# A change to a kernel

A Trainium2 kernel in raw Bass. Each change is traced through the code before it is run; then its result is given, and at the end why.

## The inputs

From the reference program:

~~~python
D_MODEL = 1024
BATCH = 1
SEQ = 2048
DEPTH = 1
DEC_BATCH = 8
DEC_SEQ = 8
PAST_LEN = 16384
PAGE_SIZE = 128
N_MEM = 256
MIX_WIDTH = 2 * D_MODEL
ML_WIDTH = D_MODEL
ML_HEADS = 4
ML_HEAD_DIM = ML_WIDTH // ML_HEADS
CONV_CH = D_MODEL // 2
CONV_K = 3
XA_WIDTH = D_MODEL // 2
XA_HEADS = 4
XA_HEAD_DIM = XA_WIDTH // XA_HEADS
CHUNK = 64
EPS = 1e-6
IN_SIZES = [ML_WIDTH] * 5 + [ML_HEADS, ML_HEADS] + [CONV_CH] * 4 + [XA_WIDTH] * 2
IN_COLS = sum(IN_SIZES)
kernel_name = "hybrid_mlstm_shortconv_memxattn_step"
_drawn_inputs = setup_inputs
def setup_inputs(seed: int = 0) -> dict:
    key = jax.random.key(seed)
    ks = jax.random.split(key, 20)
    nrm = jax.random.normal
    f32 = jnp.float32
    x_prompt = nrm(ks[0], (BATCH, SEQ, D_MODEL), f32)
    x_sample = nrm(ks[1], (DEC_BATCH, DEC_SEQ, D_MODEL), f32)
    state_mlstm_C = 0.05 * nrm(ks[2], (DEPTH, DEC_BATCH, ML_HEADS, ML_HEAD_DIM, ML_HEAD_DIM), f32)
    state_mlstm_n = 0.5 * nrm(ks[3], (DEPTH, DEC_BATCH, ML_HEADS, ML_HEAD_DIM), f32)
    state_mlstm_m = jax.random.uniform(ks[4], (DEPTH, DEC_BATCH, ML_HEADS), f32, 0.0, 4.0)
    state_conv = 0.5 * nrm(ks[5], (DEPTH, DEC_BATCH, CONV_K - 1, CONV_CH), f32)
    cache_mem_k = nrm(ks[6], (DEPTH, DEC_BATCH, N_MEM, XA_HEADS, XA_HEAD_DIM), f32)
    cache_mem_v = nrm(ks[7], (DEPTH, DEC_BATCH, N_MEM, XA_HEADS, XA_HEAD_DIM), f32)
    mem_prompt = nrm(ks[8], (BATCH, N_MEM, D_MODEL), f32)
    g_norm = 1.0 + 0.05 * nrm(ks[9], (DEPTH, D_MODEL), f32)
    w_in = nrm(ks[10], (DEPTH, D_MODEL, IN_COLS), f32) * D_MODEL ** -0.5
    forget_bias = jnp.tile(jnp.linspace(3.0, 6.0, ML_HEADS, dtype=f32), (DEPTH, 1))
    b_if = jnp.concatenate([0.1 * nrm(ks[11], (DEPTH, ML_HEADS), f32),
                            forget_bias + 0.1 * nrm(ks[12], (DEPTH, ML_HEADS), f32)], axis=-1)
    g_head = 1.0 + 0.05 * nrm(ks[13], (DEPTH, ML_WIDTH), f32)
    conv_w = nrm(ks[14], (DEPTH, CONV_K, CONV_CH), f32) * CONV_K ** -0.5
    conv_b = 0.02 * nrm(ks[15], (DEPTH, CONV_CH), f32)
    g_mem = 1.0 + 0.05 * nrm(ks[16], (DEPTH, D_MODEL), f32)
    w_mem_kv = nrm(ks[17], (DEPTH, D_MODEL, 2 * XA_WIDTH), f32) * D_MODEL ** -0.5
    w_out = nrm(ks[18], (DEPTH, MIX_WIDTH, D_MODEL), f32) * MIX_WIDTH ** -0.5
    g_final = 1.0 + 0.05 * nrm(ks[19], (D_MODEL,), f32)
    return {"x_prompt": x_prompt, "x_sample": x_sample,
            "state_mlstm_C": state_mlstm_C, "state_mlstm_n": state_mlstm_n,
            "state_mlstm_m": state_mlstm_m, "state_conv": state_conv,
            "cache_mem_k": cache_mem_k, "cache_mem_v": cache_mem_v,
            "mem_prompt": mem_prompt,
            "g_norm": g_norm, "w_in": w_in, "b_if": b_if, "g_head": g_head,
            "conv_w": conv_w, "conv_b": conv_b, "g_mem": g_mem, "w_mem_kv": w_mem_kv,
            "w_out": w_out, "g_final": g_final}
def setup_inputs(seed=0):
    import zlib
    import numpy as np
    out = dict(_drawn_inputs(seed))
    spreads = {}
    factors = {'g_head': 2.912, 'conv_b': 8.0, 'cache_mem_k': 3.737, 'cache_mem_v': 2.917}
    for name, (base, spread) in spreads.items():
        noise = np.random.default_rng([zlib.crc32(name.encode()), seed]).standard_normal(out[name].shape)
        drawn = base * np.exp(spread * noise) if base else spread * noise
        out[name] = __import__('jax').numpy.asarray(drawn.astype(out[name].dtype))
    for name, factor in factors.items():
        out[name] = (out[name] * factor).astype(out[name].dtype)
    return out
~~~

## The kernel

This version passes the check below. Parts that the changes do not touch are left out, as marked.

~~~python
from contextlib import ExitStack
import concourse.bass as bass
from concourse import mybir
F32 = mybir.dt.float32
F32R = mybir.dt.float32r
ALU = mybir.AluOpType
ACT = mybir.ActivationFunctionType
AX = mybir.AxisListType
P = 128
D = 1024
KD = D // P
T = 2048
DB, DT = 8, 8
TS = DB * DT
TT = T + TS
NT = T // P
H = 4
HD = 256
# ... lines 19 to 27 left out
KM = 8
WORK_PARTS = [(0, 1024), (1024, 1536), (1536, 2048)]
class Semaphores:
    def __init__(self, nc):
        self.nc, self.made, self.phase = nc, {}, 0
    def __getitem__(self, name):
        if name not in self.made:
            self.made[name] = self.nc.alloc_semaphore(f"{name}_{self.phase}")
# ... lines 36 to 41 left out
def wait(eng, sem, value):
    if isinstance(value, int) and value <= 0:
        return
    eng.wait_ge(sem, value)
def layer(nc, x_prompt, x_sample, st_C, st_n, st_m, st_conv, mem_k, mem_v, mem_prompt,
# ... lines 47 to 50 left out
    with ctx:
        S = Semaphores(nc)
# ... lines 53 to 55 left out
        def sb(c, name, shape, dt=F32, side="left"):
            return c.enter_context(nc.sbuf_tensor(name, shape, dt, side=side))
        w = dict(
            qk=dram("scr_qk", (16, P, TT)), xa=dram("scr_xa", (8, P, TT)), vo=dram("scr_vo", (16, P, TT)), z=dram("scr_z", (8, P, TT)),
# ... lines 60 to 65 left out
        bank = [ctx.enter_context(nc.psum_tensor(f"bank{i}", [P, 512], F32)) for i in range(8)]
        ident = sb(ctx, "ident", [P, P])
        columns = gate_columns(lambda *a: sb(ctx, *a))
        raw = sb(ctx, "raw", [P, KD, 512])
        work = sb(ctx, "work", [P, 2120])
        with ExitStack() as c:
            xf = sb(c, "xf", [P, 7, 4, HALF])
        with ExitStack() as c:
# ... lines 74 to 79 stand in the diff
            xh = sb(c01, "xh", [P, 7, 4, HALF], F32R)
            xl = sb(c01, "xl", [P, 7, 4, HALF], F32R)
            with ExitStack() as c:
                prep(nc, S, lambda *a: sb(c, *a), bank, ident, w, xf, xh, xl, raw, work, x_prompt, x_sample,
                     g_norm, mem_prompt, g_mem, w_mem_kv, w_in, mk_prompt, mv_prompt)
            with ExitStack() as c:
                project(nc, S, lambda *a: sb(c, *a), bank, ident, w, xf, convw, wstage, xh, xl, raw, work, columns, late, x_prompt, x_sample,
                        g_norm, w_in, w_out, b_if, g_head, conv_w, conv_b, st_conv, st_m, conv_prompt, conv_sample,
                        m_prompt, m_sample)
        S.phase_done()
        area = sb(ctx, "area", [P, AREA])
        nT = sb(ctx, "nT", [P, 2, DB * H])
        mask, smask = sb(ctx, "mask", [P, P]), sb(ctx, "smask", [P, 4 * DT])
        with ExitStack() as c:
# ... lines 94 to 104 stand in the diff
                sg=sb("sg", [P, 3, 2, H]))
def qk_tiles(raw):
    return raw.ap().rearrange("p k n -> p (k n)").rearrange("p (s f t) -> p s f t", s=2, f=16)
def late_weights(raw):
    return raw.ap().rearrange("p (k a) n -> p k (a n)", a=2)
# ... lines 110 to 123 left out
    at = a - PASS * s
# ... lines 125 to 133 left out
def prep(nc, S, sb, bank, ident, w, xf, xh, xl, raw, work, x_prompt, x_sample, g_norm, mem_prompt, g_mem,
# ... lines 135 to 141 left out
    sq = sb("sq", [P, D])
# ... lines 143 to 199 left out
    def _(act):
# ... lines 201 to 223 left out
        for i in range(4):
            act.wait_ge(S["kv_copied"], i + 1)
            st, kv = i // 2, i % 2
# ... lines 227 to 264 left out
    def _(pe):
        pe.wait_ge(S["ident_ready"], 1)
        done = [0]
# ... lines 268 to 314 left out
    at = FIRST_COLUMN[kind] + 2 * P * i
    return [(slice(0, 2 * P), rows[:, :, at:at + 2 * P])]
class Chain:
    def __init__(self, eng, sem, base=0):
        self.eng, self.sem, self.base, self.n = eng, sem, base, 0
# ... lines 320 to 365 left out
def project(nc, S, sb, bank, ident, w, xf, convw, wstage, xh, xl, raw, work, columns, late, x_prompt, x_sample, g_norm, w_in, w_out, b_if,
# ... lines 367 to 426 left out
        s, at = q // UNITS_A_PASS, place(q) - after
# ... lines 428 to 431 left out
        to, at = {"qk": (w["qk"], 2 * i), "v": (w["vo"], 2 * i), "o": (w["vo"], 8 + 2 * i), "z": (w["z"], 2 * i),
                  "qx": (w["xa"], 2 * i), "zx": (w["xa"], 4 + 2 * i), "cv": (w["yc"], i)}[kind]
# ... lines 434 to 445 left out
    def _(sp):
# ... lines 447 to 459 left out
        def store(q):
            if q < 0 or JOBS[q][1] == "gate":
                return
            kind, p = JOBS[q][1], CN.pair[q] % 2
            for n in stored_rows(kind)[::-1]:
                if kind in ("z", "zx"):
                    sp.wait_ge(S["post"], CN.posted[q][0] + 2 - n)
                elif kind == "cv":
                    sp.wait_ge(S["post"], CN.posted[q][0] + 1)
                else:
                    sp.wait_ge(S["out_dve"], 3 * CN.pair[q] + (2 if n else 3))
                    if n:
                        sp.wait_ge(S["out_pool"], CN.pair[q] + 1)
                sp.dma_start(dest(q, n), stage[:, p, n, :]).then_inc(late if q == N - 1 else S[f"stored{p}{n}"], 16)
# ... lines 474 to 576 left out
    def _(pool):
# ... lines 578 to 596 left out
        def add(q):
            if JOBS[q][1] == "gate":
                return
            r = CN.pair[q]
            pool.wait_ge(S["snap"], 4 * r + 4)
            before_write(pool, q, 1)
            pool.tensor_tensor(outputs(q)[1][1], snap[:, 3, :], snap[:, 1, :], ALU.add).then_inc(S["out_pool"], 1)
# ... lines 604 to 620 left out
        def sums(q):
# ... lines 622 to 624 left out
            done = sum(len(pieces(x + 1, i)) for x in range(s + 1) for i in range(6))
# ... lines 626 to 725 left out
    def _(act):
# ... lines 727 to 830 left out
        def squares(q):
# ... lines 832 to 839 left out
            done = turned_before(s, i)
# ... lines 841 to 876 left out
    def _(dve):
# ... lines 878 to 890 left out
        def evacuate(q, i):
# ... lines 892 to 896 left out
            out, src, add, n = {3: (c11, h, 0, 0), 5: (c12, g, 2, 1), 6: (c21, h, 3, 0)}[i]
# ... lines 898 to 1058 left out
        dve.memset(columns["sg"][:, 0:2], 0.0).then_inc(S["gate_set"], 1)
        dve.memset(columns["sg"][:, 2:3], 1.0).then_inc(S["gate_set"], 1)
# ... lines 1061 to 1076 left out
TILES = NT + 1
SAMPLE_JOBS = {7: 0, 11: 1}
AREA = 8200
def tile_slots(area):
    br = [area[:, at:at + 1024].rearrange("p (a h t) -> p a h t", a=2, h=H) for at in (0, 4096)]
    vo = area[:, 1024:3072].rearrange("p (f t) -> p f t", f=16)
    z = area[:, 3072:4096].rearrange("p (f t) -> p f t", f=8)
    v1 = [area[:, at:at + 1028].rearrange("p (h e) -> p h e", h=H) for at in (5120, 6148)]
    return br, vo, z, v1, area[:, 7176:8200]
def load_gates(sp, w, br, t, sem):
    c = slice(t * P, (t + 1) * P)
    sp.dma_start(br[t % 2][:, 0, :, :], w["negr"][:, c].partition_broadcast(P)).then_inc(sem, 16)
# ... lines 1089 to 1095 stand in the diff
    kraw = raw.ap().rearrange("p (b a) d -> p b a d", a=2)
    late_h, late_l = sb("x_wx_h", [P, 4, D], F32R), sb("x_wx_l", [P, 4, D], F32R)
    conv_h, conv_l = convw[:, 0], convw[:, 1]
    wxh, wxl = ([*(c[:, k, :] for k in range(4)), *(a[:, k, :] for k in range(4))]
                for c, a in ((conv_h, late_h), (conv_l, late_l)))
# ... lines 1101 to 1106 stand in the diff
    pr = four(area[:, 0:1024])
    pT = area[:, 1024:2048].rearrange("p (h s t) -> p h s t", h=H, s=2)
    mv = area[:, 2048:3072].rearrange("p (s e) -> p s e", s=2)
    xq = (xq0, four(area[:, 3072:3584]))
    xz = (four(area[:, 3584:4096]), four(area[:, 4096:4608]))
    yc = (yc0, four(area[:, 4608:5120]))
    xst = four(area[:, 5120:5632])
# ... lines 1114 to 1122 stand in the diff
        if t in SAMPLE_JOBS:
            jobs.append(("s", SAMPLE_JOBS[t]))
        jobs.append(("t", t))
    at = {job: n for n, job in enumerate(jobs)}
    s_at = [at["s", 0], at["s", 1]]
    def due(t):
        if t + 1 >= NT:
            return []
        return list(range(at["t", t] + 1, at["t", t + 1] + 1))
    WM_FIRST = 10
# ... lines 1133 to 1136 left out
    def width(t):
        return P if t < NT else TS
# ... lines 1139 to 1141 left out
    def _(sp):
# ... lines 1143 to 1150 left out
        def load_c(t):
            if 0 < t < TILES:
                wait(sp, S["cv_split"], t - 1)
                sp.dma_start(yc[t % 2][:, :, 0:width(t)], w["yc"][:, :, cols(t)].rearrange("f p t -> p f t")).then_inc(S[f"yc_loaded{t % 2}"], 16)
        def load_x(t):
            if t < TILES:
                wait(sp, S[f"acc_stored{t % 2}"], 16 * (t // 2))
                src = tile_rows(x_rows, t) if t < NT else x_smp
# ... lines 1159 to 1165 stand in the diff
        load_c(1)
        load_x(0)
        load_x(1)
        load_z(1)
        load_q(2)
        sp.dma_start(nrow[:, :], st_n[0].rearrange("b h d -> (b h) d")).then_inc(S["s_n_loaded"], 16)
        for t in range(TILES):
# ... lines 1173 to 1178 stand in the diff
            if t >= 1:
                store(t - 1)
                load_x(t + 1)
            if t == WM_FIRST:
                sp.wait_ge(S["s_K_turned"], 2 * DB)
                for a in range(2):
                    sp.dma_start(qk_tiles(raw)[:, a, :, :],
# ... lines 1186 to 1203 stand in the diff
        pool.memset(smask[:, :], 0.0).then_inc(S["mask_zero"], 1)
        pool.wait_ge(S["mask_zero"], 2)
        pool.affine_select(out=mask[:, :], in_=mask[:, :], compare_op=ALU.is_ge, fill=MASKED, base=0,
                           pattern=[[1, P]], channel_multiplier=-1).then_inc(S["mask_ready"], 1)
        pool.affine_select(out=smask[:, :], in_=smask[:, :], compare_op=ALU.is_ge, fill=MASKED, base=0,
                           pattern=[[32, 4], [1, DT]], channel_multiplier=-1).then_inc(S["mask_ready"], 1)
        pool.wait_ge(S["mask_ready"], 2)
        pool.affine_select(out=smask[:, :], in_=smask[:, :], compare_op=ALU.is_ge, fill=MASKED, base=0,
                           pattern=[[-32, 4], [0, DT]], channel_multiplier=1).then_inc(S["mask_ready"], 1)
        pool.wait_ge(S["mask_ready"], 3)
        for b in range(DB):
# ... lines 1215 to 1220 left out
            pool.dma_start(kraw[:, b % 4, :, :], mem_k[0, b].rearrange("(a s) h d -> s a (h d)", s=P)).then_inc(S[f"s_K_loaded{b % 4}"], 16)
            pool.dma_start(V[:, b, :, :], mem_v[0, b].rearrange("(a s) h d -> s a (h d)", s=P)).then_inc(S[f"s_V_loaded{b // 4}"], 16)
# ... lines 1223 to 1353 left out
    def _(act):
        def wx_high(k):
            act.activation(wxh[k], late_weights(raw)[:, k - 4, :], ACT.Copy).then_inc(S["wx_high"], 1)
        def conv_high(t):
            if t < TILES:
                wait(act, S[f"yc_loaded{t % 2}"], 16 * ((t + 1) // 2))
                wait(act, S["cv_used"], t)
                act.activation(yh[:, 0:4, 0:width(t)], yc[t % 2][:, :, 0:width(t)], ACT.Copy).then_inc(S["cv_high"], 1)
        def xa_high(t):
# ... lines 1363 to 1367 left out
            act.activation(yh[:, 4:8, 0:width(t)], xst[:, :, :] if t < NT else sy[:, :, :], ACT.Copy).then_inc(S["xa_high"], 1)
        def exps(n):
# ... lines 1370 to 1373 left out
            for g in range(4):
                act.activation(pr[:, g, :], bank[SCORE[g // 2]][:, (g % 2) * NM:(g % 2 + 1) * NM], ACT.Exp,
                               bias=nb[:, g:g + 1], scale=XA_SCALE, accum_out=sums[:, g:g + 1]).then_inc(S["exp_ready"], 1)
        def p_back(n):
            wait(act, S["pv_summed"], sum(k == "t" for k, _ in jobs[:n]))
            wait(act, S["s_pv_summed"], sum(k == "s" for k, _ in jobs[:n]))
            for i in range(2):
                act.wait_ge(S["p_turned"], 2 * n + i + 1)
                act.activation(pT[:, 2 * i:2 * i + 2, :, :],
                               bank[TURN[i]].ap().rearrange("p (h s t) -> p h s t", h=2, s=2), ACT.Copy).then_inc(S["pT_ready"], 1)
        def key_back(b, half):
            if 0 <= b < DB:
                act.wait_ge(S["s_K_turned"], 2 * b + half + 1)
                act.activation(KT[:, b, 2 * half:2 * half + 2, :], bank[SPARE].ap().rearrange("p (h s) -> p h s", h=2),
                               ACT.Copy).then_inc(S["s_KT_ready"], 1)
        def wm_high(k):
# ... lines 1390 to 1397 stand in the diff
        wx_high(5)
        wx_high(6)
        p_back(0)
# ... lines 1401 to 1403 left out
        for t in range(TILES):
# ... lines 1405 to 1409 left out
            for n in todo:
# ... lines 1411 to 1415 left out
                else:
# ... lines 1417 to 1419 left out
                    act.activation(pvs.rearrange("p j e -> p (j e)"), bank[PV][:, :], ACT.Copy).then_inc(S["s_pv_copied"], 1)
                    key_back(t - 1, 1)
            if not todo:
                key_back(t - 1, 1)
            if t == 0:
# ... lines 1425 to 1433 stand in the diff
        def wx_low(k):
            dve.wait_ge(S["wx_high"], k - 3)
            dve.tensor_tensor(wxl[k], late_weights(raw)[:, k - 4, :], wxh[k].bitcast(F32), ALU.subtract).then_inc(S["wx_low"], 1)
# ... lines 1437 to 1443 stand in the diff
                dve.wait_ge(S["cv_high"], t + 1)
                dve.tensor_tensor(yl[:, 0:4, 0:width(t)], yc[t % 2][:, :, 0:width(t)], yh[:, 0:4, 0:width(t)].bitcast(F32),
                                  ALU.subtract).then_inc(S["cv_split"], 1)
# ... lines 1447 to 1451 left out
        def largest(n):
# ... lines 1453 to 1459 left out
            dve.tensor_scalar(nb[:, :], mx[:, :], -XA_SCALE, None, ALU.mult).then_inc(S["nb_ready"], 1)
        def normalise(n):
# ... lines 1462 to 1466 left out
            for g in range(4):
                dve.tensor_scalar(pr[:, g, :], pr[:, g, :], rsum[:, g:g + 1], None, ALU.mult).then_inc(S["p_ready"], 1)
        def gate(t):
# ... lines 1470 to 1472 left out
            dve.scalar_tensor_tensor(xst[:, :, :], bank[PV].ap().rearrange("p (h t) -> p h t", h=H), 0.5,
                                     xz[t % 2], ALU.mult, ALU.mult).then_inc(S["xa_gated"], 1)
        def gate_samples(i):
            dve.wait_ge(S["s_pv_turned"], i + 1)
            for j in range(4):
                c = slice((4 * i + j) * DT, (4 * i + j + 1) * DT)
                dve.scalar_tensor_tensor(sy[:, :, c], bank[SPARE].ap().rearrange("p (j h x) -> p j h x", j=4, h=H)[:, j, :, 0:DT],
                                         0.5, sxa[:, 4:8, c], ALU.mult, ALU.mult).then_inc(S["s_gated"], 1)
        def add(t):
            r = slice(0, width(t))
            dve.wait_ge(S[f"x_loaded{t % 2}"], 16 * (t // 2 + 1))
            for n in range(2):
                c = slice(512 * n, 512 * (n + 1))
                dve.wait_ge(S["out_summed"], 2 * t + n + 1)
                dve.tensor_tensor(res[r, t % 2, c], res[r, t % 2, c], bank[OUT[n]][r, :], ALU.add).then_inc(S["res_added"], 1)
# ... lines 1488 to 1492 left out
        wx_low(6)
        conv_low(1)
        largest(1)
# ... lines 1496 to 1502 stand in the diff
            xa_low(t)
            if t:
                conv_low(t + 1)
            todo = due(t)
            for n in todo:
                largest(n + 1)
# ... lines 1509 to 1517 stand in the diff
def front_of(t):
# ... lines 1519 to 1525 stand in the diff
    ACC = 3
    UNIT_LOADS = 12
    qk = qk_tiles(raw)
    gc, wsc, emc, wcb = (columns[x] for x in ("gc", "wsc", "emc", "wcb"))
    br, vo, z, v1, th0 = tile_slots(area)
    th = [th0, wide[:, 0:1024]]
# ... lines 1532 to 1535 left out
    acc = wide[:, 3072:6144].rearrange("p (a e) -> p a e", a=ACC)
    junk = wide[:, 6144:7168]
    sq, sz, sbr = (wide[:, at:at + 128].rearrange("p (r d x) -> p r d x", r=2, d=2) for at in (7168, 7296, 7424))
# ... lines 1539 to 1546 left out
    sC = sb("m_s_C", [P, 2, 4, 2, HE])
    sv = sb("m_s_v", [P, 2, 4, HE])
    so = sb("m_s_o", [P, 2, HD])
    svo_wide, svo_last = wide[:, 7808:8192], sb("m_s_vo", [P, P])
    svo = [*(svo_wide[:, a * P:(a + 1) * P] for a in range(3)), svo_last[:, :]]
    skp = sb("m_s_kp", [P, 2, 2, P])
    snm, sW, ssw = (wide[:, at:at + SG] for at in (7552, 7584, 7616))
    sqs = wide[:, 7648:7712].rearrange("p (d x) -> p d x", d=2)
    sgc, swsc, semc = (columns["sg"][:, n] for n in range(3))
# ... lines 1556 to 1561 left out
    def width(t):
        return P if t < NT else TS
    def unit(u):
        return u // 4, u % 4
    def updates_before(t):
        return 8 * t + 8 * sum(back_of(x) is not None for x in range(t))
    def vo_bank(t, g):
# ... lines 1569 to 1574 stand in the diff
            if t >= NT:
                return
            p, c = t % 2, slice(t * P, (t + 1) * P)
            if t >= 2:
                sp.wait_ge(S["st_summed"], t - 1)
# ... lines 1580 to 1586 stand in the diff
                sp.wait_ge(S["vo_turned"], 4 * t)
                load_rows(sp, w, "vo", vo, t, S["vo_loaded"])
        def gates(t):
            if 0 < t < NT:
                sp.wait_ge(S["y_split"], 2 * t)
                load_rows(sp, w, "z", z, t, S["z_loaded"])
        def residual(s):
# ... lines 1594 to 1621 stand in the diff
            for d in range(2):
# ... lines 1623 to 1631 stand in the diff
        for t in range(NT):
            early(t + 2)
            residual(t)
            if back_of(t - 1) is not None:
# ... lines 1636 to 1645 stand in the diff
        sp.dma_start(n_prompt[0, 0].rearrange("h (a p) -> p h a", p=P), C[:, :, :, HD]).then_inc(S["state_stored"], 16)
        store_unit(UNITS - 1)
        sp.wait_ge(S["s_n_out"], 1)
# ... lines 1649 to 1653 left out
    def _(pool):
        def ahead(t):
            if t >= NT:
                return
# ... lines 1658 to 1664 stand in the diff
            for h in range(H if t else 0):
                wait(pool, S["num_summed"], 4 * (t - 1) + h + 1 if t >= 2 else 0)
                pool.tensor_tensor(qs[:, 2 * h:2 * h + 2, :], qk[:, p, 2 * h:2 * h + 2, :],
                                   br[p][:, 1, h, :].unsqueeze(1).broadcast_to([P, 2, P]),
                                   ALU.mult).then_inc(S["qs_ready"], 1)
        def ahead_unit(u):
            p = u % 2
            pool.wait_ge(S[f"unit_loaded{p}"], 16 * UNIT_LOADS * (u // 2 + 1))
            wait(pool, S["s_w_ready"], u)
            pool.tensor_tensor(snm[:, :], sbr[:, p, 0, :], smask[:, :], ALU.add).then_inc(S["s_nm_ready"], 1)
            wait(pool, S["s_num_summed"], u)
            pool.tensor_tensor(sqs[:, :, :], sq[:, p, :, :], sbr[:, p, 1, :].unsqueeze(1).broadcast_to([P, 2, SG]),
                               ALU.mult).then_inc(S["s_qs_ready"], 1)
        steps = [0]
        def power(ready, value, ss, ms, out, scale, done):
            pool.wait_ge(S[ready], value)
            pool.tensor_scalar(ms, ss, scale, EPS, ALU.mult, ALU.add).then_inc(S["pool_step"], 1)
            steps[0] += 1
            pool.wait_ge(S["pool_step"], steps[0])
            n = out.shape[1]
            pool.tensor_tensor(out, ms, half[:, 0:n], ALU.pow).then_inc(S[done], 1)
        def out_norm(t):
# ... lines 1687 to 1692 stand in the diff
            ahead(t + 1)
            power("squares_ready", 4 * t + 4, ssq[:, :], msq[:, :], rinv[:, :], 0.25 / HD, "rinv_ready")
            if back_of(t) is not None:
                power("s_squared", back_of(t) + 1, sssq[:, :], smsq[:, :], srinv[:, :], 0.25 / HD, "s_rinv_ready")
# ... lines 1697 to 1703 left out
    def _(pe):
# ... lines 1705 to 1737 left out
        def update(t, j):
            wait(pe, S["C_updated"], updates_before(t) + j - 1)
            if j == 1:
                wait(pe, S["s_y_out"], 2 * units_before(t))
                if back_of(t) is not None:
                    pe.wait_ge(S["s_t1_ready"], back_of(t) + 1)
                    pe.wait_ge(S["s_den_copied"], back_of(t) + 1)
# ... lines 1745 to 1768 left out
        def turn_vo(t, a):
# ... lines 1770 to 1776 left out
            for i in range(8 * a, 8 * a + 8):
                b = vo_bank(t, i // 4)
                m = pe.transpose(bank[b][:, (i % 4) * P:(i % 4 + 1) * P], vo[:, i, :], ident[:, :])
                if i % 4 == 3:
                    m.then_inc(S["vo_turned"], 1)
        def unit_turn_vo(u):
            pe.wait_ge(S[f"unit_loaded{u % 2}"], 16 * UNIT_LOADS * (u // 2 + 1))
            pe.wait_ge(S["v_ready"], 2 * (2 * u + 1) + 2)
            for a in range(4):
                m = pe.transpose(bank[3][:, a * P:(a + 1) * P], svo[a], ident[:, :])
            m.then_inc(S["s_vo_turned"], 1)
        def turn_y(t):
            pe.wait_ge(S["y_ready"], 4 * t + 4)
# ... lines 1790 to 1797 left out
        def turn_n():
            pe.wait_ge(S["s_n_kept"], UNITS)
            pe.wait_ge(S["s_y_out"], 2 * UNITS)
            for d in range(2):
                m = pe.transpose(bank[SPARE][:DB * H, d * P:(d + 1) * P], nT[:, d, :], ident[:, :])
            m.then_inc(S["s_n_back"], 1)
        def unit_front(t, u):
            p = u % 2
            pe.wait_ge(S[f"unit_loaded{p}"], 16 * UNIT_LOADS * (u // 2 + 1))
            wait(pe, S["C_updated"], updates_before(t + 1))
            wait(pe, S["s_y_out"], 2 * units_before(t))
            for d in range(2):
                pe.transpose(bank[SPARE][:, d * P:(d + 1) * P], skp[:, p, d, :], ident[:, :])
            for d in range(2):
                m = pe.matmul(bank[SPARE][:, 2 * P:2 * P + SG], skp[:, p, d, :], sq[:, p, d, :], start=(d == 0), stop=(d == 1),
# ... lines 1813 to 1829 left out
        def unit_turn_y(t, u):
# ... lines 1831 to 1834 left out
            m.then_inc(S["s_y_turned"], 1)
# ... lines 1836 to 1873 left out
    def _(act):
# ... lines 1875 to 1880 left out
        def keys(t):
# ... lines 1882 to 1884 left out
            for h in range(H):
                act.wait_ge(S["k_turned"], 2 * t + h // 2 + 1)
                act.activation(kw[:, h, :], bank[1 + h // 2][:, (h % 2) * HD:(h % 2 + 1) * HD], ACT.Copy,
                               scale=wsc[:, h, t:t + 1]).then_inc(S["kw_ready"], 1)
        def squares(t):
# ... lines 1890 to 1892 left out
            for h in range(H):
                act.wait_ge(S["t1_ready"], 4 * t + h + 1)
                wait(act, S["squares_ready"], 4 * t + h)
                act.activation(junk[:, 0:HD], th[p][:, h * HD:(h + 1) * HD], ACT.Square,
                               scale=rden[:, h:h + 1], accum_out=ssq[:, h:h + 1]).then_inc(S["squares_ready"], 1)
        def out_square(s):
            r = slice(0, width(OUTS[s]))
            act.wait_ge(S["res_added"], 2 * s + 2)
            act.activation(junk[r, :], acc[r, s % ACC, :], ACT.Square, accum_out=oss[r, s:s + 1]).then_inc(S["out_squared"], 1)
        def vo_back(t):
            if t >= NT:
                return
            p = t % 2
            wait(act, S["dC_summed"], updates_before(t - 2) + 8 if t >= 2 else 0)
            for a in range(2):
                act.wait_ge(S["vo_turned"], 4 * t + a + 1)
                act.activation(v1[p][:, 2 * a:2 * a + 2, 0:HD], bank[vo_bank(t, a)].ap().rearrange("p (h e) -> p h e", h=2),
                               ACT.Copy).then_inc(S["v_ready"], 1)
            wait(act, S["y_turned"], 2 * (t - 1))
            for a in range(2):
                act.wait_ge(S["vo_turned"], 4 * t + a + 3)
                act.activation(th[p][:, 512 * a:512 * (a + 1)], bank[vo_bank(t, 2 + a)][:, :], ACT.Tanh,
                               scale=0.5).then_inc(S["th_ready"], 1)
        def unit_vo_back(u):
            p = u % 2
            act.wait_ge(S["s_vo_turned"], u + 1)
            if u == 0:
                act.wait_ge(S["s_cleared"], 1)
            wait(act, S["s_y_turned"], u - 1)
            for j in range(4):
                rows = slice(32 * j, 32 * j + DT)
                act.activation(sv[rows, p, j, 0:HD], bank[3][rows, 0:HD], ACT.Copy).then_inc(S["s_v_ready"], 1)
            act.activation(so[:, p, :], bank[3][:, HD:2 * HD], ACT.Tanh, scale=0.5).then_inc(S["s_vo_ready"], 1)
        def y_high(t):
            wait(act, S["out_summed"], 2 * t if t < NT - 1 else 2 * (NT - 1))
            for i in range(2):
                act.wait_ge(S["y_gated"], 2 * t + i + 1)
                act.activation(yh[:, 4 * i:4 * i + 4, :], z[:, 4 * i:4 * i + 4, :], ACT.Copy).then_inc(S["y_high"], 1)
        def store(s):
            t = OUTS[s]
            act.wait_ge(S["out_ready"], s + 1)
            dst = tile_rows(y_prompt[0], t) if t < NT else y_sample.rearrange("b t d -> (b t) d")
            act.dma_start(dst, acc[0:width(t), s % ACC, :]).then_inc(S[f"y_stored{s % ACC}"], 16)
        def unit_front(u):
# ... lines 1937 to 1943 left out
            act.activation(skw[:, :, :], bank[SPARE][:, 0:2 * P].rearrange("p (d x) -> p d x", d=2), ACT.Copy,
                           scale=swsc[:, i, h:h + 1]).then_inc(S["s_kw_ready"], 1)
# ... lines 1946 to 1955 left out
        for t in range(NT):
            u = back_of(t)
            weights(t + 1)
            if t >= 2:
                out_square(t - 2)
                act.wait_ge(S["out_squared"], t - 1)
# ... lines 1962 to 1974 left out
            if t >= 2:
                store(t - 2)
        act.wait_ge(S["s_y_out"], 2 * UNITS)
# ... lines 1978 to 1987 stand in the diff
    def _(dve):
        for tile in (skp.ap(), svo_wide, svo_last[:, :]):
            dve.memset(tile, 0.0).then_inc(S["s_padded"], 1)
        for p in range(2):
            dve.memset(v1[p][:, :, HD:HE], 1.0).then_inc(S["ones"], 1)
# ... lines 1993 to 1995 left out
        def score_weights(t):
# ... lines 1997 to 2001 left out
            dve.scalar_tensor_tensor(sw[:, :, :], bank[0].ap().rearrange("p (h t) -> p h t", h=H), K_SCALE, nm,
                                     ALU.mult, ALU.mult).then_inc(S["sw_ready"], 1)
        def add(s):
            r = slice(0, width(OUTS[s]))
            dve.wait_ge(S[f"acc_loaded{s % ACC}"], 16 * (s // ACC + 1))
            for n in range(2):
                c = slice(512 * n, 512 * (n + 1))
                dve.wait_ge(S["out_summed"], 2 * s + n + 1)
                dve.tensor_tensor(acc[r, s % ACC, c], acc[r, s % ACC, c], bank[OUT[n]][r, :], ALU.add).then_inc(S["res_added"], 1)
        def final_norm(s):
            r = slice(0, width(OUTS[s]))
            if s == 0:
                dve.wait_ge(S["gf_loaded"], 16)
            dve.wait_ge(S["out_rstd"], s + 1)
            dve.scalar_tensor_tensor(acc[r, s % ACC, :], acc[r, s % ACC, :], ors[r, s:s + 1], gf[r, :],
                                     ALU.mult, ALU.mult).then_inc(S["out_ready"], 1)
        def y_gate(t):
            wait(dve, S["z_loaded"], 16 * t)
            for i in range(2):
                zi = z[:, 4 * i:4 * i + 4, :]
                dve.wait_ge(S["y_turned"], 2 * t + i + 1)
                dve.tensor_tensor(zi, bank[3 + i].ap().rearrange("p (f t) -> p f t", f=4), zi,
                                  ALU.mult).then_inc(S["y_gated"], 1)
# ... lines 2025 to 2029 left out
        def first_half(t):
            p = t % 2
            dve.wait_ge(S["th_ready"], 2 * t + 2)
            for h in range(H):
# ... lines 2034 to 2036 left out
                dve.scalar_tensor_tensor(o, o, 1.0, bank[1 + h][:, 0:HD], ALU.add, ALU.mult).then_inc(S["t1_ready"], 1)
# ... lines 2038 to 2044 left out
        def update(t, j):
# ... lines 2046 to 2055 left out
            dve.scalar_tensor_tensor(c, c, decay, bank[DC[j % 2]][:, 0:HE], ALU.mult, ALU.add).then_inc(S["C_updated"], 1)
        def second_half(t):
# ... lines 2058 to 2063 left out
            for h in range(H):
                y = th[p][:, h * HD:(h + 1) * HD]
                dve.tensor_scalar(y, y, coef[:, h:h + 1], None, ALU.mult).then_inc(S["y_ready"], 1)
        def n_of(u):
            i, h = unit(u)
            return nT.ap().rearrange("p d (b h) -> p b d h", h=H)[:, 4 * i:4 * i + 4, :, h]
        def unit_weights(u):
            dve.wait_ge(S[f"unit_loaded{u % 2}"], 16 * UNIT_LOADS * (u // 2 + 1))
            dve.tensor_copy(sC[:, u % 2, :, :, HD], n_of(u)).then_inc(S["s_n_set"], 1)
            dve.wait_ge(S["s_kw_ready"], u + 1)
            dve.wait_ge(S["s_w_ready"], u + 1)
            wait(dve, S["s_num_summed"], u)
            dve.scalar_tensor_tensor(ssw[:, :], bank[SPARE][:, 2 * P:2 * P + SG], K_SCALE, sW[:, :],
                                     ALU.mult, ALU.mult).then_inc(S["s_sw_ready"], 1)
        def unit_first_half(u):
            (i, h), p = unit(u), u % 2
            dve.wait_ge(S["s_num_summed"], u + 1)
            dve.tensor_copy(sden[:, :], bank[SPARE][:, HD:HE]).then_inc(S["s_den_copied"], 1)
            dve.scalar_tensor_tensor(so[:, p, :], so[:, p, :], 1.0, bank[SPARE][:, 0:HD], ALU.add,
                                     ALU.mult).then_inc(S["s_t1_ready"], 1)
# ... lines 2084 to 2090 left out
        def unit_second_half(u):
# ... lines 2092 to 2097 left out
            dve.tensor_copy(n_of(u), sC[:, p, :, :, HD]).then_inc(S["s_n_kept"], 1)
            dve.wait_ge(S["s_t1_ready"], u + 1)
            dve.tensor_scalar(so[:, p, :], so[:, p, :], scoef[:, :], None, ALU.mult).then_inc(S["s_y_ready"], 1)
        def unit_y_gate(u):
            i, h = unit(u)
            dve.wait_ge(S["s_y_turned"], u + 1)
            for d in range(2):
                by_seq = sy[:, 2 * h + d, SG * i:SG * (i + 1)].rearrange("p (j t) -> p j t", j=4)
                dve.tensor_tensor(by_seq, bank[SPARE][:, d * P:(d + 1) * P].rearrange("p (j x) -> p j x", j=4)[:, :, 0:DT],
                                  sz[:, u % 2, d, :].rearrange("p (j t) -> p j t", j=4), ALU.mult).then_inc(S["s_y_out"], 1)
        score_weights(0)
        dve.wait_ge(S["s_cleared"], 1)
        for j in range(4):
            dve.memset(sv[32 * j:32 * j + DT, :, j, HD:HE], 1.0).then_inc(S["ones"], 1)
        for t in range(NT):
# ... lines 2113 to 2130 left out
            if u is not None:
                unit_y_gate(u)
            y_gate(t)
# ... lines 2134 to 2142 stand in the diff
        "w_out", "g_final"]
_OUTS = [(1, T, D), (DB, DT, D), (1, 1, H, HD, HD), (1, 1, H, HD), (1, 1, H), (1, 1, 2, CC), (1, 1, NM, H, XD),
         (1, 1, NM, H, XD), (1, DB, H, HD, HD), (1, DB, H, HD), (1, DB, H), (1, DB, 2, CC)]
# ... lines 2146 to 2156 left out
~~~

## The check

Each version is built for the chip and then run in the instruction-level simulator with its race detector on. The run must end, and the outputs must be finite and agree with the reference within bounds. A version can fail by a data race, a semaphore race, a deadlock, NaN or inf, wrong values, a read of memory that it has not written, or a refusal by the build. The simulator fills memory that was never written with NaN and refuses most reads of bytes that still belong to an earlier tile.

## Change 1, to the kernel above

~~~diff
--- before.py
+++ after.py
@@ -74,6 +74,7 @@
             wide = sb(c, "m_wide", [P, 8 * D])
         convw = sb(ctx, "convw", [P, 2, 4, D], F32R)
         late = nc.alloc_semaphore("late_stored")
+        acc_late = nc.alloc_semaphore("last_sums_stored")
         with ExitStack() as c01:
             wstage = sb(c01, "wstage", [P, D])
             spare = sb(c01, "spare", [P, 640])
@@ -94,11 +95,11 @@
             kv = sb(c, "s_kv", [P, 16, D])
         wmh, wml = sb(ctx, "wm_h", [P, KM, D], F32R), sb(ctx, "wm_l", [P, KM, D], F32R)
         with ExitStack() as c:
-            attend(nc, S, lambda *a: sb(c, *a), bank, w, ident, raw, work, convw, late, area, nT, mask, smask, kv, wmh, wml, work[:, 2112:2120],
+            attend(nc, S, lambda *a: sb(c, *a), bank, w, ident, raw, work, convw, late, acc_late, area, nT, mask, smask, kv, wmh, wml, work[:, 2112:2120],
                    mem_k, mem_v, mv_prompt, w_out, x_prompt, x_sample, st_n)
         S.phase_done()
         with ExitStack() as c:
-            recur(nc, S, lambda *a: sb(c, *a), bank, w, ident, raw, work, wide, area, nT, mask, smask, columns, wmh,
+            recur(nc, S, lambda *a: sb(c, *a), bank, w, ident, raw, work, wide, acc_late, area, nT, mask, smask, columns, wmh,
                   wml, g_final, st_C, C_prompt, n_prompt, C_sample, n_sample, y_prompt, y_sample)
 def gate_columns(sb):
     return dict(gc=sb("gc", [P, H, NT]), wsc=sb("wsc", [P, H, NT]), emc=sb("emc", [P, H, NT]), wcb=sb("wcb", [P, H * NT]),
@@ -1089,7 +1090,7 @@
     sp.dma_start(br[t % 2][:, 1, :, :], w["a"][:, c].partition_broadcast(P)).then_inc(sem, 16)
 def load_rows(sp, w, name, tile, t, sem):
     sp.dma_start(tile, w[name][:, :, t * P:(t + 1) * P].rearrange("f p t -> p f t")).then_inc(sem, 16)
-def attend(nc, S, sb, bank, w, ident, raw, work, convw, late, area, nT, mask, smask, kv, wmh, wml, gh, mem_k, mem_v, mv_prompt, w_out,
+def attend(nc, S, sb, bank, w, ident, raw, work, convw, late, acc_late, area, nT, mask, smask, kv, wmh, wml, gh, mem_k, mem_v, mv_prompt, w_out,
            x_prompt, x_sample, st_n):
     KT = kv[:, 0:DB, :].rearrange("p b (h s) -> p b h s", h=H)
     V = kv[:, DB:2 * DB, :].rearrange("p b (a d) -> p b a d", a=2)
@@ -1101,6 +1102,7 @@
     res = sb("x_res", [P, 2, D])
     yh, yl = sb("x_yh", [P, KM, P], F32R), sb("x_yl", [P, KM, P], F32R)
     nrow = sb("x_nrow", [DB * H, HD])
+    wst_other = sb("x_wst", [P, D])
     def four(ap):
         return ap.rearrange("p (h t) -> p h t", h=4)
     mkT, xq0, yc0 = (four(work[:, a:b]) for a, b in WORK_PARTS)
@@ -1114,9 +1116,9 @@
     pvs = four(area[:, 5632:6144])
     sxa = area[:, 6144:6656].rearrange("p (f t) -> p f t", f=8)
     sy = four(area[:, 6656:6912])
-    wst = area[:, 6912:7936]
+    wst = (area[:, 6912:7936], wst_other[:, :])
     br, vo, z, _, _ = tile_slots(area)
-    mx, nb, sums, rsum = (sb("x_" + x, [P, H]) for x in ("mx", "nb", "sums", "rsum"))
+    mx, nb, sums, rsum = (work[:, 2048 + H * i:2048 + H * (i + 1)] for i in range(4))
     OUT, SCORE, TURN, PV, SPARE = (6, 7), (0, 1), (2, 3), 4, 5
     jobs = []
     for t in range(NT):
@@ -1159,7 +1161,8 @@
                 sp.dma_start(res[0:width(t), t % 2, :], src).then_inc(S[f"x_loaded{t % 2}"], 16)
         def store(t):
             sp.wait_ge(S["res_added"], 2 * t + 2)
-            sp.dma_start(w["acc"][t * P:t * P + width(t), :], res[0:width(t), t % 2, :]).then_inc(S[f"acc_stored{t % 2}"], 16)
+            done = acc_late if t >= NT - 1 else S[f"acc_stored{t % 2}"]
+            sp.dma_start(w["acc"][t * P:t * P + width(t), :], res[0:width(t), t % 2, :]).then_inc(done, 16)
         load_q(1)
         sp.dma_start(mv[:, :, :], mv_prompt[0, 0].rearrange("(a s) h d -> s a (h d)", s=P)).then_inc(S["values_loaded"], 16)
         load_z(0)
@@ -1173,6 +1176,11 @@
             load_q(t + 3)
             load_z(t + 2)
             load_c(t + 2)
+            for n in range(2):
+                k = 2 * (t - WM_FIRST) + n
+                if 0 <= k < KM:
+                    wait(sp, S["wm_low"], k - 1)
+                    sp.dma_start(wst[n], w_out[0, k * P:(k + 1) * P, :]).then_inc(S[f"wst_loaded{n}"], 16)
             if t == 2:
                 sp.wait_ge(late, 32)
                 sp.dma_start(sxa[:, :, :], w["xa"][:, :, T:TT].rearrange("f p t -> p f t")).then_inc(S["s_xa_loaded"], 16)
@@ -1186,18 +1194,16 @@
                                  w["qk"][:, :, a * P:(a + 1) * P].rearrange("f p t -> p f t")).then_inc(S["qk_loaded"], 16)
             if t == NT - 1:
                 sp.wait_ge(S["xa_gated"], NT)
+                sp.wait_ge(S["cv_split"], NT)
                 load_gates(sp, w, br, 0, S["first_loaded"])
+                load_gates(sp, w, br, 1, S["first_loaded"])
                 load_rows(sp, w, "vo", vo, 0, S["first_loaded"])
                 load_rows(sp, w, "z", z, 0, S["first_loaded"])
-            k = t - WM_FIRST + 1
-            if 0 <= k < KM:
-                wait(sp, S["wm_low"], k)
-                sp.dma_start(wst, w_out[0, k * P:(k + 1) * P, :]).then_inc(S["wst_loaded"], 16)
         store(NT)
         sp.wait_ge(S["qk_loaded"], 32)
-        sp.wait_ge(S["first_loaded"], 16 * 4)
-        sp.wait_ge(S["acc_stored0"], 16 * 9)
-        sp.wait_ge(S["acc_stored1"], 16 * 8)
+        sp.wait_ge(S["first_loaded"], 16 * 6)
+        sp.wait_ge(S["acc_stored0"], 16 * 8)
+        sp.wait_ge(S["acc_stored1"], 16 * 7)
     @block.gpsimd
     def _(pool):
         pool.memset(mask[:, :], 0.0).then_inc(S["mask_zero"], 1)
@@ -1390,8 +1396,8 @@
             if 0 <= k < KM:
                 if k == 0:
                     act.wait_ge(S["s_pv_summed"], 2)
-                act.wait_ge(S["wst_loaded"], 16 * (k + 1))
-                act.activation(wmh[:, k, :], wst, ACT.Copy, scale=gh[:, k:k + 1]).then_inc(S["wm_high"], 1)
+                act.wait_ge(S[f"wst_loaded{k % 2}"], 16 * (k // 2 + 1))
+                act.activation(wmh[:, k, :], wst[k % 2], ACT.Copy, scale=gh[:, k:k + 1]).then_inc(S["wm_high"], 1)
         conv_high(0)
         wx_high(4)
         exps(0)
@@ -1425,9 +1431,8 @@
                 act.wait_ge(S["s_n_turned"], 1)
                 act.activation(nT[:, :, :], bank[SPARE][:, 0:2 * DB * H].rearrange("p (d r) -> p d r", d=2),
                                ACT.Copy).then_inc(S["s_n_copied"], 1)
-            wm_high(t - WM_FIRST)
-            if t == NT:
-                wm_high(KM - 1)
+            for n in range(2):
+                wm_high(2 * (t - WM_FIRST) + n)
     @block.vector
     def _(dve):
         ch = Chain(dve, S["x_step"])
@@ -1437,7 +1442,7 @@
         def wm_low(k):
             if 0 <= k < KM:
                 dve.wait_ge(S["wm_high"], k + 1)
-                dve.scalar_tensor_tensor(wml[:, k, :], wst, gh[:, k:k + 1], wmh[:, k, :].bitcast(F32), ALU.mult,
+                dve.scalar_tensor_tensor(wml[:, k, :], wst[k % 2], gh[:, k:k + 1], wmh[:, k, :].bitcast(F32), ALU.mult,
                                          ALU.subtract).then_inc(S["wm_low"], 1)
         def conv_low(t):
             if t < TILES:
@@ -1496,7 +1501,7 @@
         normalise(1)
         wx_low(7)
         for t in range(TILES):
-            if t:
+            if t and len(due(t - 1)) < 2:
                 add(t - 1)
             if t < NT:
                 gate(t)
@@ -1509,9 +1514,9 @@
                 normalise(n + 1)
                 if jobs[n][0] == "s":
                     gate_samples(jobs[n][1])
-            wm_low(t - WM_FIRST)
-            if t == NT:
-                wm_low(KM - 1)
+                    add(t)
+            for n in range(2):
+                wm_low(2 * (t - WM_FIRST) + n)
         add(NT)
     ctx.close()
 UNITS = 8
@@ -1519,7 +1524,7 @@
     return t // 2 if t % 2 == 0 and t // 2 < UNITS else None
 def back_of(t):
     return t // 2 if t > 0 and t % 2 == 1 and t // 2 < UNITS else None
-def recur(nc, S, sb, bank, w, ident, raw, work, wide, area, nT, mask, smask, columns, wmh, wml, g_final, st_C, C_prompt,
+def recur(nc, S, sb, bank, w, ident, raw, work, wide, acc_late, area, nT, mask, smask, columns, wmh, wml, g_final, st_C, C_prompt,
           n_prompt, C_sample, n_sample, y_prompt, y_sample):
     HE = HD + 1
     SG = 4 * DT
@@ -1569,6 +1574,27 @@
         return (3, 4, 6, 7)[g] if t == 0 else (3, 4, 1, 2)[g]
     def units_before(t):
         return sum(back_of(x) is not None for x in range(t))
+    def load_unit(dma, u):
+        if u >= UNITS:
+            return
+        (i, h), p = unit(u), u % 2
+        c = slice(T + SG * i, T + SG * (i + 1))
+        sem = S[f"unit_loaded{p}"]
+        wait(dma, S[f"s_stored{p}"], 32 * (u // 2))
+        wait(dma, S["s_y_turned"], u - 1)
+        wait(dma, S["s_vo_turned"], u)
+        for d in range(2):
+            at = slice(d * P, (d + 1) * P)
+            dma.dma_start(sC[:, p, :, d, 0:HD], st_C[0, 4 * i:4 * i + 4, h, at, :].rearrange("b p e -> p b e")).then_inc(sem, 16)
+            dma.dma_start(skp[:, p, d, :].rearrange("p (j x) -> p j x", j=4)[:, :, 0:DT],
+                         w["qk"][8 + 2 * h + d, :, c].rearrange("p (j t) -> p j t", j=4)).then_inc(sem, 16)
+        dma.dma_start(sq[:, p, :, :], w["qk"][2 * h:2 * h + 2, :, c].rearrange("f p t -> p f t")).then_inc(sem, 16)
+        dma.dma_start(sbr[:, p, 0, :], w["negr"][h:h + 1, c].partition_broadcast(P)).then_inc(sem, 16)
+        dma.dma_start(sbr[:, p, 1, :], w["a"][h:h + 1, c].partition_broadcast(P)).then_inc(sem, 16)
+        for a in range(4):
+            dma.dma_start(svo[a].rearrange("p (j x) -> p j x", j=4)[:, :, 0:DT],
+                         w["vo"][8 * (a // 2) + 2 * h + a % 2, :, c].rearrange("p (j t) -> p j t", j=4)).then_inc(sem, 16)
+        dma.dma_start(sz[:, p, :, :], w["z"][2 * h:2 * h + 2, :, c].rearrange("f p t -> p f t")).then_inc(sem, 16)
     @block.sync
     def _(sp):
         def early(t):
@@ -1580,7 +1606,7 @@
                 wait(sp, S["qs_ready"], 4 * (t - 2))
                 sp.dma_start(qk[:, p, :, :], w["qk"][:, :, c].rearrange("f p t -> p f t")).then_inc(S[f"qk_loaded{p}"], 16)
                 sp.wait_ge(S["nm_ready"], t - 1)
-            if t:
+            if t >= 2:
                 load_gates(sp, w, br, t, S[f"br_loaded{p}"])
         def values(t):
             if 0 < t < NT:
@@ -1594,28 +1620,9 @@
             if s < TILES:
                 p, t = s % ACC, OUTS[s]
                 wait(sp, S[f"y_stored{p}"], 16 * (s // ACC))
+                if t >= NT - 1:
+                    sp.wait_ge(acc_late, 32)
                 sp.dma_start(acc[0:width(t), p, :], w["acc"][t * P:t * P + width(t), :]).then_inc(S[f"acc_loaded{p}"], 16)
-        def load_unit(u):
-            if u >= UNITS:
-                return
-            (i, h), p = unit(u), u % 2
-            c = slice(T + SG * i, T + SG * (i + 1))
-            sem = S[f"unit_loaded{p}"]
-            wait(sp, S[f"s_stored{p}"], 32 * (u // 2))
-            wait(sp, S["s_y_turned"], u - 1)
-            wait(sp, S["s_vo_turned"], u)
-            for d in range(2):
-                at = slice(d * P, (d + 1) * P)
-                sp.dma_start(sC[:, p, :, d, 0:HD], st_C[0, 4 * i:4 * i + 4, h, at, :].rearrange("b p e -> p b e")).then_inc(sem, 16)
-                sp.dma_start(skp[:, p, d, :].rearrange("p (j x) -> p j x", j=4)[:, :, 0:DT],
-                             w["qk"][8 + 2 * h + d, :, c].rearrange("p (j t) -> p j t", j=4)).then_inc(sem, 16)
-            sp.dma_start(sq[:, p, :, :], w["qk"][2 * h:2 * h + 2, :, c].rearrange("f p t -> p f t")).then_inc(sem, 16)
-            sp.dma_start(sbr[:, p, 0, :], w["negr"][h:h + 1, c].partition_broadcast(P)).then_inc(sem, 16)
-            sp.dma_start(sbr[:, p, 1, :], w["a"][h:h + 1, c].partition_broadcast(P)).then_inc(sem, 16)
-            for a in range(4):
-                sp.dma_start(svo[a].rearrange("p (j x) -> p j x", j=4)[:, :, 0:DT],
-                             w["vo"][8 * (a // 2) + 2 * h + a % 2, :, c].rearrange("p (j t) -> p j t", j=4)).then_inc(sem, 16)
-            sp.dma_start(sz[:, p, :, :], w["z"][2 * h:2 * h + 2, :, c].rearrange("f p t -> p f t")).then_inc(sem, 16)
         def store_unit(u):
             (i, h), p = unit(u), u % 2
             sp.wait_ge(S["C_updated"], updates_before(2 * u + 1) + 16)
@@ -1623,9 +1630,6 @@
                 at = slice(d * P, (d + 1) * P)
                 sp.dma_start(C_sample[0, 4 * i:4 * i + 4, h, at, :].rearrange("b p e -> p b e"),
                              sC[:, p, :, d, 0:HD]).then_inc(S[f"s_stored{p}"], 16)
-        early(1)
-        sp.wait_ge(S["s_padded"], 3)
-        load_unit(0)
         values(1)
         sp.dma_start(swcb[:, :, :], w["wc"][H * NT:].rearrange("(h b) -> h b", h=H).partition_broadcast(P)).then_inc(S["s_gates_loaded"], 16)
         sp.dma_start(gf[:, :], row_bcast(g_final, P)).then_inc(S["gf_loaded"], 16)
@@ -1636,10 +1640,10 @@
                 store_unit(back_of(t - 1))
             values(t + 2)
             if t == 0:
-                load_unit(1)
+                load_unit(sp, 1)
             gates(t + 1)
             if back_of(t - 1) is not None:
-                load_unit(back_of(t - 1) + 2)
+                load_unit(sp, back_of(t - 1) + 2)
         residual(NT)
         sp.wait_ge(S["C_updated"], updates_before(NT))
         sp.dma_start(C_prompt[0, 0].rearrange("h (a p) e -> p h a e", p=P), C[:, :, :, 0:HD]).then_inc(S["state_stored"], 16)
@@ -1658,7 +1662,7 @@
             p = t % 2
             if t >= 2:
                 pool.wait_ge(S[f"qk_loaded{p}"], 16 * (t // 2))
-            wait(pool, S[f"br_loaded{p}"], 32 * ((t + 1) // 2))
+            wait(pool, S[f"br_loaded{p}"], 32 * (t // 2))
             wait(pool, S["sw_ready"], t)
             pool.tensor_tensor(nm[:, :, :], br[p][:, 0, :, :], mask[:, :].unsqueeze(1).broadcast_to([P, H, P]),
                                ALU.add).then_inc(S["nm_ready"], 1)
@@ -1687,6 +1691,8 @@
             power("out_squared", t + 1, oss[:, t:t + 1], oms[:, t:t + 1], ors[:, t:t + 1], 1.0 / D, "out_rstd")
         ahead(0)
         pool.memset(sv.ap(), 0.0).then_inc(S["s_cleared"], 1)
+        pool.wait_ge(S["s_padded"], 3)
+        load_unit(pool, 0)
         pool.wait_ge(S["s_cleared"], 1)
         pool.wait_ge(S["set"], 2)
         for t in range(NT):
@@ -1978,10 +1984,14 @@
         act.activation(syh[:, :, :], sy[:, :, :], ACT.Copy).then_inc(S["s_y_high"], 1)
         act.wait_ge(S["s_n_back"], 1)
         act.activation(nrow[:, :], bank[SPARE][:DB * H, 0:HD], ACT.Copy).then_inc(S["s_n_out"], 1)
-        for s in range(NT - 2, TILES):
-            out_square(s)
-            act.wait_ge(S["out_squared"], s + 1)
-            store(s)
+        out_square(NT - 2)
+        out_square(NT - 1)
+        act.wait_ge(S["out_squared"], NT)
+        store(NT - 2)
+        out_square(NT)
+        act.wait_ge(S["out_squared"], NT + 1)
+        store(NT - 1)
+        store(NT)
         for p in range(ACC):
             act.wait_ge(S[f"y_stored{p}"], 16 * len(range(p, TILES, ACC)))
     @block.vector
@@ -2134,9 +2144,12 @@
             y_low(t)
         dve.wait_ge(S["s_y_high"], 1)
         dve.tensor_tensor(syl[:, :, :], sy[:, :, :], syh[:, :, :].bitcast(F32), ALU.subtract).then_inc(S["s_y_split"], 1)
-        for s in range(NT - 2, TILES):
-            add(s)
-            final_norm(s)
+        add(NT - 2)
+        add(NT - 1)
+        final_norm(NT - 2)
+        add(NT)
+        final_norm(NT - 1)
+        final_norm(NT)
     ctx.close()
 _INS = ["x_prompt", "x_sample", "state_mlstm_C", "state_mlstm_n", "state_mlstm_m", "state_conv", "cache_mem_k",
         "cache_mem_v", "mem_prompt", "g_norm", "w_in", "b_if", "g_head", "conv_w", "conv_b", "g_mem", "w_mem_kv",
~~~

### Trace

1. The hunks, in order.
- Top level: new semaphore `acc_late`, passed to `attend` and `recur`.
- `attend` buffers: `wst_other` ([P, D], 4096 B) is new, `wst` becomes a pair, and `mx, nb, sums, rsum` move to `work[:, 2048:2064]`.
- `attend` SP: the stores of tiles 15 and 16 signal `acc_late`. Two `wst` loads per trip replace one. `br[1]` is preloaded, and the final waits change.
- `attend` ACT and DVE: two `wm_high`/`wm_low` per trip, and `add(t)` moves for tiles with two due jobs.
- `recur` front: `load_unit` takes an engine and unit 0 goes to Pool. `early(1)` goes, and the `br_loaded` count changes.
- `recur` tail: `residual` gains an `acc_late` wait, and the ACT and DVE tails are reordered.

2. Space in `attend`, in bytes per partition, from the printed allocations. `kv` appears to be opened and closed before `wmh`, and `wide` before `convw`, so each pair shares bytes.
- ident 512, columns 1024+96, raw 16384, work 8480: 26496.
- convw 32768 gives 59264. Area 32800, nT 256, mask 512 and smask 128 give 92960.
- `wmh`+`wml` 65536 gives 158496.
- `late_h`+`late_l` 32768 gives 191264. `res` 8192 gives 199456. `yh`+`yl` 8192, `nrow` 1024 and `x_wst` 4096 give 212768.
The Trainium skill's SBUF page gives about 208 KiB usable, 212992 B. The printed sum just fits, though hidden lines could add to it. `work` columns 2048..2064 lie above `WORK_PARTS` (end 2048) and below `gh` at 2112.

3. `wst` ring. At t=10, k=0 and 1 wait on nothing. At t=11, k=2 waits `wm_low`>=1 and k=3 waits >=2. At t=13, k=6 and 7 wait >=5 and >=6. Slot k%2 was last read by `wm_low(k-2)`, which is count k-1, and that low follows its `wm_high`. ACT waits `16 * (k // 2 + 1)` per slot: 16 for k=0 and 1, 64 for k=6 and 7. Could SP block itself? At t=11 it needs the lows of DVE trip 10, whose x, conv and query loads were issued by SP trip 9. That wait can be met.

4. `wmh`/`wml` over `kv`. Is `kv` dead at t=10? `due(10)` holds sample job 1 and tile 11, and `act.wait_ge(S["s_pv_summed"], 2)` guards k=0. Every later high follows on ACT, and every low follows its high. Closed.

5. `br[1]` preload writes area 4096:5120, which is `xz[1]` and `yc[1]`. The last odd tile is 15. `xa_gated`>=16 covers `gate(15)`. `cv_split`>=16 covers `conv_low(15)`, itself after `cv_high`. Tile 16's conv load goes to `yc0` in `work`. `first_loaded` gets 2+2+1+1 = 6 increments of 16, matching `16 * 6`.

6. `br_loaded` in `recur`: t=1 waits 0, t=2 waits 32 on semaphore 0 from `early(2)`, t=3 waits 32 on semaphore 1 from `early(3)`. The counts agree.

7. Store counts. Even tiles 0..14 make 8 and odd tiles 1..13 make 7, matching the final waits. `load_x(16)` waits 128 and `load_x(15)` waits 112; both are reached. `acc_late` collects 32, and `residual` waits for all 32, so the DRAM read of rows of tiles 15 and 16 is ordered.

8. `add(t)` for t=6 and 10 now runs after `gate_samples`, and is skipped at t+1 by `len(due(t - 1)) < 2`. Tile order of `res_added` is kept. Whether PE issues tile 6's output product before the next job lies in omitted lines.

9. Unit 0 on Pool waits `s_padded`>=3, produced by DVE's first instructions. SP no longer waits `s_padded` before unit 1. Is `skp[:, 1]` written unordered after the memset? `wait(dma, S["s_vo_turned"], u)` with u=1 needs PE's unit 0 turn, which needs unit 0's load, which Pool issued after `s_padded`. That orders it.

10. Tails. DVE runs add 14, add 15, norm 14, add 16, norm 15, norm 16. ACT squares 14 and 15 before storing 14, and squares 16 before storing 15. `residual(16)` uses slot 1 and waits `y_stored1` 80 (s=1,4,7,10,13), so it does not depend on 14 or 15. No cycle shows.

11. Back to `acc_late`, on the side of the SBUF source. `store(15)` reads `res[:, 1, :]` and `store(16)` reads `res[0:64, 0, :]`. The old final waits (16*9, 16*8) covered both reads. The new ones (16*8, 16*7) cover neither, and no printed line in `attend` waits for `acc_late`. `x_res` then belongs to a closed context. Is it reused?

12. `recur` allocates its `c` from the same offset, 158496. `res` lies 32768..40960 bytes above it, slot 1 at 36864..40960. Printed `recur` buffers are `sC` 16448, `sv` 8224, `so` 2048, `svo_last` 512 and `skp` 2048: 29280 together. Omitted lines must also hold `nm`, `sw`, `qs`, `kw`, `yh`, `yl`, `gf`, `sy`, `syh`, `syl`, whose printed uses imply roughly 30 KiB. `wide` has only columns 1024:3072 (8 KiB) unaccounted for, while `raw` and `area` are taken. The stack should therefore pass 40960. With 8 to 24 KiB ahead of `sC`, the window falls on `sC`, `sv` or `skp`; the exact offset is omitted.

13. Are writes there ordered after the stores? `pool.memset(sv.ap(), 0.0)`, the DVE memset of `skp` and `load_unit(pool, 0)` into `sC` run at the start of `recur` with no `acc_late` wait. The only such wait is SP's `if t >= NT - 1`, near the end. Buffers used only at the end (`syh`, `syl`, `nrow`) total about 5 KiB and cannot fill the 8 KiB window. The Trainium skill's DMA page states that only the full completion increment shows that a DMA is finished, so neither issue order nor an engine reaching the block's end orders the read.

14. Weighing: rings, counts and tails close. The open fault is the write-after-read on `res`, freed while two stores still read it, met at the start of `recur`. Lesser risks are the narrow space margin and the hidden PE order. The forecast is a data race; the doubt is the unseen layout.

Verdict before the run: it fails with a data race (chance of passing: 29 in 100).

### Result

The version failed with a data race.

~~~text
RaceCondition: Single-core race (core 0)
WRITE(m_s_v) without proper synchronization with prior op READ(x_res) that updates last_sums_stored to 16, but this WRITE only waited on last_sums_stored >= 0. The prior op is SDMA packets on HWDGE queue of SP (qSPDynamicHW) engines 0,1,2,3,4,5,6,7,8,9,10,11,12,13,14,15 (#505 on engine 0).
Prior Instruction I-19384 :  SP DMACopy wait:S[res_added_1]>=32 out=[dt.float32@scr_acc_set+1966080:[[1024, 128], [1, 1024]]] in=[dt.float32@x_res_set+1024:[[2048, 128], [1, 1024]]] queue=qSPDynamicHW mode=Copy oob_is_err=True cce_op=AluOpType.bypass single_packet=False ant_dge_precooked=True  update:S[last_sums_stored]+=16
Current Instruction I-22217 :  PL Memset out=[dt.float32@m_s_v_set:[[2056, 128], [1, 2056]]] mode=Const constant=0  update:S[s_cleared_2]++1
~~~

## Trying a fix

Steps 11 to 13 found it: Pool's `m_s_v` memset lacks a wait for tile 15's store (offset 1966080) from `x_res`. Pool needs `acc_late` at 32 before these bytes' first writes; the patch gives DVE the same wait. ACT's tail has the same slip: `out_square(NT - 1)` rewrites `junk` without waiting for its predecessor.

~~~diff
--- before.py
+++ after.py
@@ -1691,4 +1691,5 @@
             power("out_squared", t + 1, oss[:, t:t + 1], oms[:, t:t + 1], ors[:, t:t + 1], 1.0 / D, "out_rstd")
         ahead(0)
+        pool.wait_ge(acc_late, 32)
         pool.memset(sv.ap(), 0.0).then_inc(S["s_cleared"], 1)
         pool.wait_ge(S["s_padded"], 3)
@@ -1986,4 +1987,5 @@
         act.activation(nrow[:, :], bank[SPARE][:DB * H, 0:HD], ACT.Copy).then_inc(S["s_n_out"], 1)
         out_square(NT - 2)
+        act.wait_ge(S["out_squared"], NT - 1)
         out_square(NT - 1)
         act.wait_ge(S["out_squared"], NT)
@@ -1997,4 +1999,5 @@
     @block.vector
     def _(dve):
+        dve.wait_ge(acc_late, 32)
         for tile in (skp.ap(), svo_wide, svo_last[:, :]):
             dve.memset(tile, 0.0).then_inc(S["s_padded"], 1)
~~~

Both stores are issued in `attend`, so 32 is reachable. Pool's wait covers `sv` and unit 0; PE's `s_vo_turned` carries the order to unit 1. DVE's wait covers `svo_last` and `skp`. Square 14 makes `out_squared` 15, so ACT's wait adds no cycle. From the overlap with `m_s_v`, buffers before `sC` likely end below `x_res`. The remaining doubt is an omitted early write, or a later fault in `recur` that the first stop hid. Chance of passing: 79 in 100.

The patched version stopped with an error in the simulator.

~~~text
RuntimeError: Attempt to update semaphore #127 unit_loaded0_2 but it's being used by a software dma
~~~

### A second try, on top of the first

The first race no longer shows, and a fault that it hid now does. The message names `unit_loaded0`, already in use by a software DMA when another update comes. `load_unit(pool, 0)` issues unit 0's 12 DMAs from Pool, whose DMAs are software-generated. `load_unit(sp, back_of(t - 1) + 2)` then issues units 2, 4 and 6 from SP, in hardware, on the same semaphore, because `sem` is `S[f"unit_loaded{p}"]` with p = u % 2. The simulator refuses that mixture; the counts are sound. A repair can give the semaphore one kind of DMA. A separate semaphore for unit 0 would alter the waits `16 * UNIT_LOADS * (u // 2 + 1)` on several engines. Issuing unit 0 from SP, before `values(1)` and after `s_padded`, leaves every count as it is.

~~~diff
--- before.py
+++ after.py
@@ -1631,4 +1631,6 @@
                 sp.dma_start(C_sample[0, 4 * i:4 * i + 4, h, at, :].rearrange("b p e -> p b e"),
                              sC[:, p, :, d, 0:HD]).then_inc(S[f"s_stored{p}"], 16)
+        sp.wait_ge(S["s_padded"], 3)
+        load_unit(sp, 0)
         values(1)
         sp.dma_start(swcb[:, :, :], w["wc"][H * NT:].rearrange("(h b) -> h b", h=H).partition_broadcast(P)).then_inc(S["s_gates_loaded"], 16)
@@ -1693,6 +1695,4 @@
         pool.wait_ge(acc_late, 32)
         pool.memset(sv.ap(), 0.0).then_inc(S["s_cleared"], 1)
-        pool.wait_ge(S["s_padded"], 3)
-        load_unit(pool, 0)
         pool.wait_ge(S["s_cleared"], 1)
         pool.wait_ge(S["set"], 2)
~~~

All eight units now come from SP, so neither `unit_loaded` semaphore mixes kinds, and unit 0 still contributes 12 increments of 16. SP waits for DVE's three memsets, which wait only for the two stores issued in `attend`; no cycle arises. The `s_padded` wait orders the loads into `skp` and `svo`, and also carries the `acc_late` order. The remaining risk is a later fault in `recur`, whose body and tail have perhaps not yet been simulated. Chance of passing: 84 in 100.

The patched version passed the check.

The run confirms that both reported faults are gone, in the simulator only; the patched version was not run on a chip. The patch cures them. It gives up unit 0's load on Pool, and SP waits for `s_padded` again. No run tested the wait between the squares alone, and neither it nor the DVE wait is shown to be needed. A wait for `acc_late` at SP's end in `attend` would also mend the race, but would give up the stores' overlap with `recur`.

## Why change 1 failed

A phase may write over bytes only once it is ordered after the DMAs that still read them. In the kernel before the change, the closing waits `16 * 9` and `16 * 8` of `attend` covered both stores.

A chip could be harmed: the Trainium skill's DMA page says only the full count shows that a DMA has finished, so the memset could put zeros into rows still being stored. Not run on a chip.

The second fault has its own rule, which comes from the simulator's refusal: a semaphore in use by software DMAs takes no update from a hardware DMA. Before the change every unit was issued from SP.

The trace in hindsight. The forecast of a data race was right, for the right cause. Steps 11 to 13 decided it, and the result settles the layout doubt for `m_s_v`, which step 12 derived partly from omitted lines.

Step 9 follows the order of unit 0 and unit 1 but leaves unasked that unit 0 on Pool and unit 2 on SP share `unit_loaded0`. The first race hid this second fault, and the run after the first try reported it. Step 14 missed it too, since it names the write-after-read on `res` as the one open fault.

Step 10 says that no cycle shows, but it never asks what orders the two adjacent squares, both writing `junk`, with no wait between them in the changed tail. No run reported that pair. Step 12 is false where it says that `wide` has only columns 1024:3072 unaccounted for: no printed line names columns 7712:7808 either, and the step leaves out `work`, which `recur` also receives. Steps 2 and 8 rested on left-out lines; the patched version's pass shows that neither the space margin nor the hidden PE order stops it.

To carry over. When a DMA's completion moves to another semaphore and the closing wait of a phase shrinks to match, check who now waits for that DMA's read of its SBUF source before the next phase writes over those bytes. When a load moves to another engine, check also which kind of DMA that engine issues and which other DMAs signal the same semaphore.
